# A change to a kernel

A Trainium2 kernel in raw Bass. Each change is traced through the code before it is run; then its result is given, and at the end why.

## The inputs

From the reference program:

~~~python
D_MODEL = 1024
BATCH = 1
SEQ = 512
DEPTH = 2
RET_HEADS = 4
RET_QK_DIM = D_MODEL // RET_HEADS
RET_V_DIM = 2 * RET_QK_DIM
RET_QK_W = RET_HEADS * RET_QK_DIM
RET_V_W = RET_HEADS * RET_V_DIM
RET_CHUNK = 128
ROPE_BASE = 10000.0
SB_HEADS = 16
SB_DIM = 64
SB_W = SB_HEADS * SB_DIM
SB_BLOCK = 128
D_FF = 4 * D_MODEL
N_MOD = 6
EPS = 1e-6
GN_EPS = 1e-5
IN_SPLITS = (RET_QK_W, RET_QK_W, RET_V_W, RET_V_W, SB_W, SB_W, SB_W, D_MODEL, D_MODEL)
IN_W = sum(IN_SPLITS)
kernel_name = "hybrid_retention_stickbreaking_gated_block"
_drawn_inputs = setup_inputs
def setup_inputs(seed: int = 0) -> dict:
    key = jax.random.key(seed)
    ks = jax.random.split(key, 16)
    f32 = jnp.float32
    def w(k, shape, fan_in):
        return jax.random.normal(k, shape, f32) * (fan_in ** -0.5)
    def gain(k, shape):
        return 1.0 + 0.02 * jax.random.normal(k, shape, f32)
    return {
        "x": jax.random.normal(ks[0], (BATCH, SEQ, D_MODEL), f32),
        "c": jax.random.normal(ks[1], (BATCH, D_MODEL), f32),
        "norm_mix_g": gain(ks[2], (DEPTH, D_MODEL)),
        "w_in": w(ks[3], (DEPTH, D_MODEL, IN_W), D_MODEL),
        "w_ret_out": w(ks[4], (DEPTH, RET_V_W, D_MODEL), RET_V_W),
        "w_sb_out": w(ks[5], (DEPTH, SB_W, D_MODEL), SB_W),
        "w_mix_out": w(ks[6], (DEPTH, D_MODEL, D_MODEL), D_MODEL),
        "norm_mlp_g": gain(ks[7], (DEPTH, D_MODEL)),
        "w_up": w(ks[8], (DEPTH, D_MODEL, D_FF), D_MODEL),
        "w_down": w(ks[9], (DEPTH, D_FF, D_MODEL), D_FF),
        "w_ada": w(ks[10], (DEPTH, D_MODEL, N_MOD * D_MODEL), D_MODEL),
        "b_ada": 0.02 * jax.random.normal(ks[11], (DEPTH, N_MOD * D_MODEL), f32),
        "final_g": gain(ks[12], (D_MODEL,)),
    }
def setup_inputs(seed=0):
    import zlib
    import numpy as np
    out = dict(_drawn_inputs(seed))
    spreads = {}
    factors = {'norm_mix_g': 3.283, 'norm_mlp_g': 2.876, 'final_g': 2.878}
    for name, (base, spread) in spreads.items():
        noise = np.random.default_rng([zlib.crc32(name.encode()), seed]).standard_normal(out[name].shape)
        drawn = base * np.exp(spread * noise) if base else spread * noise
        out[name] = __import__('jax').numpy.asarray(drawn.astype(out[name].dtype))
    for name, factor in factors.items():
        out[name] = (out[name] * factor).astype(out[name].dtype)
    return out
~~~

## The kernel

This version passes the check below. Parts that the changes do not touch are left out, as marked.

~~~python
import math
from contextlib import ExitStack
import numpy as np
import concourse.bass as bass
from concourse import mybir
P = 128
D = 1024
OUT_ORDER = [(t + 2 * pair, half) for pair in range(2) for half in range(2) for t in range(2)]
SEQ = 512
DEPTH = 2
KT = D // P
TB = SEQ // P
UNIT = 256
IN_W = 11264
RET_HEADS, RET_QK, RET_V = 4, 256, 512
SB_HEADS, SB_DIM = 16, 64
SB_GROUPS = SB_HEADS * SB_DIM // UNIT
# ... lines 18 to 24 left out
RET_LOOPS = RET_HEADS // 2
RET_PAIRS = 8
SB_FIRST = RET_LOOPS * RET_PAIRS * 2
SB_LOOP = SB_FIRST + 3
# ... lines 29 to 41 left out
ADA_BATCH = 4
# ... lines 43 to 49 left out
OFF = [0, 512, 1024, 896]
WID = [SEQ - P * j for j in range(TB)]
# ... lines 52 to 54 left out
HALVES = (slice(0, HALF), slice(HALF, SEQ))
NORM_STEPS = 2 * KT
BIG = 3.0e38
class Chain:
    def __init__(self, eng, sem):
        self.eng, self.sem, self.base, self.count = eng, sem, 0, 0
    def mark(self, ins):
        ins.then_inc(self.sem, 1)
        self.count += 1
    def settle(self):
        self.eng.wait_ge(self.sem, self.base + self.count)
    def link(self, ins):
        self.mark(ins)
        self.settle()
def hybrid_trunk(nc, x, c, norm_mix_g, w_in, w_ret_out, w_sb_out, w_mix_out, norm_mlp_g,
# ... lines 70 to 72 left out
    ds = bass.ds
    EXP_LN = "natural_log_exp_and_others"
    ctx = ExitStack()
    with ctx:
        def sb(name, shape, dt=f32):
            return ctx.enter_context(nc.sbuf_tensor(name, shape, dt))
        def sem(name):
            return ctx.enter_context(nc.semaphore(name))
        x_T = sb("x_T", [P, KT, SEQ])
        h_hi = sb("h_hi", [P, KT, SEQ], f32r)
        h_lo = sb("h_lo", [P, KT, SEQ], f32r)
        y_base = nc.sbuf_base
        y_hi = sb("y_hi", [P, KT, SEQ], f32r)
        y_lo = sb("y_lo", [P, KT, SEQ], f32r)
        first_y = nc.alloc_sbuf_tensor_at("first_y", [P, 2, KT, SEQ], f32, offset=y_base)
        ya = sb("ya", [P, KT, SEQ])
        w_raw = sb("w_raw", [P, 2, KT, UNIT])
        w_hi = sb("w_hi", [P, 4, KT, P], f32r)
        w_lo = sb("w_lo", [P, 4, KT, P], f32r)
        slab = sb("slab", [P, 4 * CAUSAL])
        WORK = 9216
# ... lines 94 to 99 stand in the diff
        upto = sb("upto", [P, P])
        before = sb("before", [P, P + 1])
        mod = sb("mod", [P, (DEPTH * MODS + 2) * KT])
        vecs = sb("vecs", [P, 6, KT])
        c_act = sb("c_act", [P, KT])
        one_c = sb("one_c", [P, 1])
        lane_c = sb("lane_c", [P, 1])
        n_scale = sb("n_scale", [P, 2 * DEPTH * KT])
        n_shift = sb("n_shift", [P, 2 * DEPTH * KT])
        eps_c = sb("eps_c", [P, 1])
        gn_eps_c = sb("gn_eps_c", [P, 1])
        def part(at, *shape):
            n = math.prod(shape)
            assert at + n <= WORK
            v = work[:, at:at + n]
            if len(shape) == 2:
                v = v.rearrange("p (a b) -> p a b", a=shape[0])
            if len(shape) == 3:
                v = v.rearrange("p (a b c) -> p a b c", a=shape[0], b=shape[1])
            return v
        row_sum = part(4096, 2, SEQ)
        c_lane = part(5120, KT, LANE)
        rows = part(8192, P)
        ada_raw = slab[:, 0:2 * KT * UNIT].rearrange("p (s k n) -> p s k n", s=2, k=KT)
        ada_sum = slab[:, 2 * KT * UNIT:(2 * KT + ADA_BATCH) * UNIT].rearrange("p (s n) -> p s n", s=ADA_BATCH)
        first_raw = (part(0, KT, SEQ), slab[:, 0:KT * SEQ].rearrange("p (k n) -> p k n", k=KT),
                     first_y[:, 0, :, :], first_y[:, 1, :, :])
        x_tok = ya[:, :, :].rearrange("p a b -> p (a b)").rearrange("p (t d) -> p t d", t=TB)
        qk = part(0, 4, SEQ)
        v_lo = y_lo[:, 4:8, :]
        g_ret = part(4096, TB, SEQ)
        p_ret = part(P_AT, CAUSAL)
        p_hi = y_hi[:, 4:8, :].rearrange("p a b -> p (a b)")[:, 0:CAUSAL]
        rope_t = part(8192, 2, SEQ)
        rot = part(7680, SEQ)
        gated_t = rot
        stats = sb("stats", [P, TB, 6])
        moments = sb("moments", [P, TB, 2])
# ... lines 138 to 145 stand in the diff
        gate_t = part(8704, SEQ)
        sg = part(0, KT, SEQ)
        merged_t = part(4096, 2, SEQ)
# ... lines 149 to 159 stand in the diff
        at_layer = (part(6144, 2, SEQ), part(7168, SEQ))
        at_mlp = (part(0, 2, SEQ), part(1024, SEQ))
        TAIL_BANKS = (4, 5)
        def rstd_of(t):
            return att[:, t, 0:HALF]
        def scaled(g):
            return att[:, 2 + g % 2, 0:HALF]
        def tail_late(j):
            return att[:, TAIL_BANKS[j], 0:HALF]
        def turned_out(t, half):
            return proj[:, half, :] if t == 0 else att[:, (2, 4, 0)[t - 1] + half, :]
# ... lines 171 to 173 left out
        ADA_BANK = RET_BANKS[2]
        def row_at(i):
            return OFF[TB - 1 - i]
        def row_wid(i):
            return P * (i + 1)
        def scores_of(a):
            return att_flat[:, 3 * a * SEQ:3 * a * SEQ + CAUSAL]
        rows_in, consts_in = sem("rows_in"), sem("consts_in")
        x_in, out_stored = sem("x_in"), sem("out_stored")
        first_in = [sem(f"first_in{i}") for i in range(FIRST_PAIRS)]
        ada_in = [sem("ada_in0"), sem("ada_in1")]
        ada_summed, ada_turned, ada_taken = sem("ada_summed"), sem("ada_turned"), sem("ada_taken")
        rows_done, rows_copied = sem("rows_done"), sem("rows_copied")
        first_turned, first_taken = sem("first_turned"), sem("first_taken")
        decay_in, rope_in = sem("decay_in"), sem("rope_in")
        raw_in = [sem("raw_in0"), sem("raw_in1")]
        consts_made, vecs_turned, vecs_ready = sem("consts_made"), sem("vecs_turned"), sem("vecs_ready")
        x_turned, x_ready, x_ready_dve = sem("x_turned"), sem("x_ready"), sem("x_ready_dve")
        c_sig, c_ready, c_spread, mods_ready = sem("c_sig"), sem("c_ready"), sem("c_spread"), sem("mods_ready")
        hi_ready, lo_ready = sem("hi_ready"), sem("lo_ready")
        proj_done = sem("proj_done")
        bank_free = [sem("bank_free0"), sem("bank_free1")]
        squared, sq_used, ms_done, rstd_ready = sem("squared"), sem("sq_used"), sem("ms_done"), sem("rstd_ready")
        x_normed, h_half, h_ready = sem("x_normed"), sem("h_half"), sem("h_ready")
        tail_done, tail_added = sem("tail_done"), sem("tail_added")
        qk_rotated = sem("qk_rotated")
        scores_done, probs_ready, ret_done = sem("scores_done"), sem("probs_ready"), sem("ret_done")
        v_half, probs_made, probs_half = sem("v_half"), sem("probs_made"), sem("probs_half")
        moments_ready, ret_rstd_ready, ret_normed = (
            sem("moments_ready"), sem("ret_rstd_ready"), sem("ret_normed"))
        ret_turned, ret_gated, sig_ready = sem("ret_turned"), sem("ret_gated"), sem("sig_ready")
# ... lines 205 to 211 stand in the diff
        y_turned, y_stored, y_stored_dve = (
            sem("y_turned"), sem("y_stored"), sem("y_stored_dve"))
        dve_own, act_own = sem("dve_own"), sem("act_own")
        def tiles(w):
            return w.rearrange("l (k p) n -> p l k n", p=P)
        win_v, wret_v, wsb_v, wmix_v, wup_v, wdown_v, wada_v = map(
            tiles, (w_in, w_ret_out, w_sb_out, w_mix_out, w_up, w_down, w_ada))
        block = ctx.enter_context(nc.Block())
        @block.sync
        def _(sp):
# ... lines 222 to 224 left out
            def load_ada(layer, i, k):
                if k < ADA_BATCH:
                    src = wada_v[:, ds(layer, 1), :, ds((ADA_FIRST + k) * UNIT + i * (ADA_LOOP * UNIT), UNIT)]
                else:
                    src = wada_v[:, ds((layer + i) % DEPTH, 1), :, ds((i + 1) % RET_LOOPS * (ADA_LOOP * UNIT) + (k - ADA_BATCH) * UNIT, UNIT)]
# ... lines 230 to 235 left out
            for i in range(FIRST_PAIRS):
                for part_of in range(2):
                    col = part_of * D + i * UNIT
                    sp.dma_start(first_raw[i][:, :, part_of * UNIT:(part_of + 1) * UNIT],
                                 wada_v[:, 0:1, :, col:col + UNIT].rearrange("p l k n -> p (l k) n")).then_inc(first_in[i], 16)
                if i == 0:
                    load(0, 0, win_v[:, 0:1, :, RQ:RQ + UNIT])
            load(0, 1, win_v[:, 0:1, :, RK:RK + UNIT])
            for layer in range(DEPTH):
                l1 = ds(layer, 1)
# ... lines 246 to 284 left out
            sp.wait_ge(out_stored, 16 * TB)
        @block.gpsimd
        def _(pool):
# ... lines 288 to 303 left out
            pool.sem_inc(lo_ready, LO_CREDIT)
            with pool.Fori(0, UNITS // 2) as v:
                for s in range(4):
                    pool.wait_ge(hi_ready, 4 * v + s + 1)
                    for part_of in range(4):
                        ks = slice(2 * part_of, 2 * part_of + 2)
                        ins = pool.tensor_tensor(w_lo[:, s, ks, :], w_raw[:, s // 2, ks, P * (s % 2):P * (s % 2 + 1)],
                                                 w_hi[:, s, ks, :], ALU.subtract)
                    ins.then_inc(lo_ready, 1)
        @block.scalar
        def _(act):
# ... lines 315 to 329 left out
            for k in range(KT):
                if k % 2:
                    act.wait_ge(x_turned, k + 1)
                    act.activation(x_T[:, k, :], att[:, k % 6, :], ACT.Copy).then_inc(x_ready, 1)
# ... lines 334 to 337 left out
            def split_weights(pair, unit, j, part_of=None):
                s = unit % 2
                if part_of != 1:
                    act.wait_ge(raw_in[s], 16 * (pair + unit // 2 + 1))
                ks = slice(0, KT) if part_of is None else slice(KT // 2 * part_of, KT // 2 * (part_of + 1))
                ins = act.activation(w_hi[:, 2 * s + j, ks, :], w_raw[:, s, ks, P * j:P * (j + 1)], ACT.Copy)
                if part_of != 0:
                    ins.then_inc(hi_ready, 1)
            def products(pair, unit, j):
                act.wait_ge(proj_done, 4 * pair + 2 * unit + j + 1)
            def added(pair, unit, half):
                act.wait_ge(bank_free[half], 2 * pair + unit + 2)
            def root(n, t):
# ... lines 351 to 353 left out
                act.activation(rstd, rstd, ACT.Exp, scale=-0.5).then_inc(rstd_ready, 1)
            def copy_rows(i):
                act.wait_ge(rows_done, i + 1)
                act.activation(row_sum[:, i % 2, :], att[:, 4 + i % 2, :], ACT.Copy).then_inc(rows_copied, 1)
            def first_root():
                act.wait_ge(ms_done, 2)
                own.link(act.activation(att[:, 0, :], att[:, 0, :], ACT.Ln, bias=eps_c[:, :]))
                act.activation(att[:, 0, :], att[:, 0, :], ACT.Exp, scale=-0.5).then_inc(rstd_ready, 2)
# ... lines 362 to 366 left out
            def high_half(n, g):
# ... lines 368 to 371 left out
                act.activation(h_hi[:, k, HALVES[t]], scaled(g), ACT.Identity,
                               bias=n_shift[:, ds(KT * n + k, 1)]).then_inc(h_half, 1)
# ... lines 374 to 395 left out
            def sigmoid(dst, src):
                ins = act.activation(dst, src, ACT.Sigmoid)
                act.preload_act_table_set(EXP_LN)
                return ins
            for layer in range(DEPTH):
# ... lines 401 to 414 left out
                for i in range(RET_LOOPS):
                    pair = first + RET_PAIRS * i
                    for j in range(2):
                        head = 4 * layer + 2 * i + j
                        u = 6 * j
                        for unit in (u, u + 1):
                            for half in range(2):
                                products(pair, unit, half)
                                if unit == u and half == 0:
                                    act.dma_start(decay_t[:, :], decay[:, ds(2 * i + j, 1), :].rearrange("p a n -> p (a n)")
                                                  ).then_inc(decay_in, 16)
                                split_weights(pair, unit + 2, half)
                        for unit in (u + 2, u + 3):
                            for half in range(2):
                                products(pair, unit, half)
                                col = UNIT * (unit - u - 2)
                                act.activation(v_hi[:, 2 * half:2 * half + 2, col:col + UNIT],
                                               proj[:, half, :].rearrange("p (a n) -> p a n", a=2),
                                               ACT.Copy).then_inc(v_half, 1)
                            for half in range(2):
                                split_weights(pair, unit + 2, half)
                        for n, j in enumerate((0, 1, 3, 2)):
                            act.wait_ge(probs_made, 4 * head + n + 1)
                            act.activation(p_hi[:, OFF[j]:OFF[j] + WID[j]], p_ret[:, OFF[j]:OFF[j] + WID[j]],
                                           ACT.Copy).then_inc(probs_half, 1)
                        for n in range(4):
                            if n == 2:
                                act.preload_act_table_set(EXP_LN)
                                act.wait_ge(moments_ready, head + 1)
                                own.link(act.activation(ret_rstd[:, :], moments[:, :, 1], ACT.Ln, bias=gn_eps_c[:, :],
                                                        scale=1.0 / RET_V))
                                act.activation(ret_rstd[:, :], ret_rstd[:, :], ACT.Exp,
                                               scale=-0.5).then_inc(ret_rstd_ready, 1)
                            unit, half = u + 4 + n // 2, n % 2
                            products(pair, unit, half)
                            act.activation(g_ret[:, n, :], proj[:, half, :], ACT.Sigmoid).then_inc(sig_ready, 1)
                            split_weights(pair, unit + 2, half)
                        act.preload_act_table_set(EXP_LN)
                    for unit in range(12, 16):
# ... lines 454 to 470 stand in the diff
                    products(pair, unit, half)
                    sigmoid(dst, proj[:, half, :]).then_inc(done, 1)
                    split_weights(pair, unit + 2, half)
                def logs(n):
                    for a in range(2):
                        act.wait_ge(z_done, 2 * n + a + 1)
                        own.link(act.activation(terms[:, a, :], scores_of(a), ACT.Abs))
                        own.link(act.activation(terms[:, a, :], terms[:, a, :], ACT.Exp, scale=-1.0))
                        act.activation(terms[:, a, :], terms[:, a, :], ACT.Ln, bias=1.0).then_inc(log_ready, 1)
                def weights(n, a):
                    act.wait_ge(logits_ready, 2 * n + a + 1)
                    act.activation(logits[:, a, :], logits[:, a, :], ACT.Exp).then_inc(weights_exp, 1)
                def head_pair_out(n, tile):
# ... lines 484 to 496 stand in the diff
                    for half in range(2):
                        act.wait_ge(gate_used, 8 * layer + 2 * g + half + 1)
                        products(pair, at, half)
                        act.activation(gate_t, proj[:, half, :], ACT.Sigmoid).then_inc(bank_free[half], 1)
                        if half == 0:
                            split_weights(pair, at + 2, 0)
                    act.preload_act_table_set(EXP_LN)
# ... lines 504 to 516 stand in the diff
                        split_weights(pair, at + 4, 0)
                        products(pair, at + 2, 1)
                        act.activation(sg[:, 3, :], proj[:, 1, :], ACT.Sigmoid).then_inc(bank_free[1], 1)
                        act.preload_act_table_set(EXP_LN)
                        weights(n + 1, 0)
                        split_weights(pair, at + 4, 1)
                        weights(n + 1, 1)
                        gate(pair, at + 3, 0, sg[:, 4, :], bank_free[0])
                        gate(pair, at + 3, 1, sg[:, 5, :], bank_free[1])
                    else:
                        store_v(pair, at + 2, 0)
                        weights(n + 1, 0)
                        store_v(pair, at + 2, 1)
                        for half in range(2):
                            split_weights(pair, at + 4, half)
                        weights(n + 1, 1)
                        for half in range(2):
                            store_q(pair, at + 3, half)
                    head_pair_out(n + 1, ds(2 * g + 1, 1))
                for g in range(SB_GROUPS - 1):
                    group(first + 2 * g, g, SB_LOOP, False)
                group(first, SB_GROUPS - 1, SB_LAST, True)
                for half in range(2):
                    gate(first, GB_LAST, half, sg[:, 6 + half, :], bank_free[half])
                for m in range(4):
                    for half in range(2):
                        act.wait_ge(merged_sum, KT * layer + 2 * m + half + 1)
                        act.activation(h_hi[:, 2 * m + half, :], merged_t[:, half, :], ACT.Copy).then_inc(merged_half, 1)
                        split_weights(first, SB_OUT + m + 2, half)
                for m in range(3):
                    for half in range(2):
                        products(first, MIX + m, half)
                        split_weights(first, MIX + m + 2, half)
# ... lines 550 to 554 left out
                def up(pair, f):
                    for m in range(4):
                        for half in range(2):
                            k = 2 * m + half
                            products(pair, MLP + m, half)
                            act.activation(relu_t[:, half, :], proj[:, half, :], ACT.Relu).then_inc(bank_free[half], 1)
                            act.wait_ge(u_ready, KT * (4 * layer + f) + k + 1)
                            act.activation(y_hi[:, k, :], u_t[:, half, :], ACT.Copy).then_inc(u_half, 1)
# ... lines 563 to 583 left out
            for n, (t, half) in enumerate(OUT_ORDER):
                if n % 2 == 1:
                    act.wait_ge(y_turned, n + 1)
                    act.activation(x_tok[:, t, SEQ * half:SEQ * (half + 1)], turned_out(t, half), ACT.Copy).then_inc(y_stored, 1)
        @block.tensor
        def _(pe):
# ... lines 590 to 625 left out
            def first_products(ks):
                for j in range(2):
                    if ks[0] == 0:
                        pe.wait_ge(lo_ready, j + 1 + LO_CREDIT)
                        pe.wait_ge(bank_free[j], 1)
# ... lines 631 to 664 left out
            def half_unit(pair, unit, j, hi, lo, tile_ready=None, between=None):
                slot = 2 * (unit % 2) + j
                pe.wait_ge(lo_ready, 4 * pair + 2 * unit + j + 1 + LO_CREDIT)
                pe.wait_ge(bank_free[j], 2 * pair + unit + 1)
# ... lines 669 to 680 left out
            def first_unit(pair, unit, hi, lo, tile_ready, steps):
                k0 = 0
                for step in steps:
                    for j in range(2):
                        slot = 2 * (unit % 2) + j
                        if k0 == 0:
                            pe.wait_ge(lo_ready, 4 * pair + 2 * unit + j + 1 + LO_CREDIT)
                            pe.wait_ge(bank_free[j], 2 * pair + unit + 1)
# ... lines 689 to 697 left out
            def token_unit(pair, unit):
                slot = 2 * (unit % 2)
                pe.wait_ge(lo_ready, 4 * pair + 2 * unit + 2 + LO_CREDIT)
                for t in range(TB):
                    if t % 2 == 0:
                        pe.wait_ge(bank_free[t // 2], 2 * pair + unit + 1)
# ... lines 704 to 716 left out
            def tail_unit(n, pair, unit, hi, lo, buffers):
                for t in range(2):
                    for j in range(2):
                        slot = 2 * (unit % 2) + j
                        if t == 0:
                            pe.wait_ge(lo_ready, 4 * pair + 2 * unit + j + 1 + LO_CREDIT)
                            pe.wait_ge(bank_free[j], 2 * pair + unit + 1)
                        dst = proj[:, j, HALVES[0]] if t == 0 else tail_late(j)
# ... lines 725 to 731 left out
            def normed_unit(n, pair, unit, buffers):
                for t in range(2):
                    k0 = 0
                    for step in (1, 1, 1, 1, 1, 1, 1, 1) if t == 0 else (1, 1, 1, 1, 4):
                        for j in range(2):
                            slot = 2 * (unit % 2) + j
                            if t == k0 == 0:
                                pe.wait_ge(lo_ready, 4 * pair + 2 * unit + j + 1 + LO_CREDIT)
                                pe.wait_ge(bank_free[j], 2 * pair + unit + 1)
# ... lines 741 to 751 left out
            for layer in range(DEPTH):
                first = layer * LAYER_PAIRS
                for i in range(RET_LOOPS):
                    pair = first + RET_PAIRS * i
                    for h in range(2):
# ... lines 757 to 767 left out
                        for j in range(TB):
                            for half in range(2):
                                last = pe.matmul(att_flat[:, OFF[j]:OFF[j] + WID[j]],
                                                 qk[:, 2 + half, P * j:P * (j + 1)], qk[:, half, P * j:SEQ],
# ... lines 772 to 777 left out
                        pe.wait_ge(bank_free[1], 2 * pair + u + 5)
                        for t in range(TB):
# ... lines 780 to 783 left out
                            for j in range(t + 1):
                                at = OFF[j] + P * (t - j)
                                for n, (p, v) in enumerate(((p_hi, v_hi), (p_hi, v_lo), (p_lo, v_hi))):
# ... lines 787 to 790 left out
                        pe.wait_ge(ret_normed, 4 * head + TB)
                        for e in range(4):
                            for t in range(TB):
                                last = pe.transpose(att[:, TURNED_BANKS[e], P * t:P * (t + 1)],
                                                    qk[:, t, P * e:P * (e + 1)], ident[:, :])
                            last.then_inc(ret_turned, 1)
                        half_unit(pair, u + 5, 1, h_hi, h_lo)
                    def gated_ready(k):
                        pe.wait_ge(ret_gated, 4 * (4 * layer + 2 * i) + k + 1)
                    first_unit(pair, 12, y_hi, y_lo, gated_ready, (4, 4))
                    for m in range(1, 4):
                        whole_unit(pair, 12 + m, y_hi, y_lo)
# ... lines 803 to 820 stand in the diff
                        for i in range(j, TB):
                            at = 3 * a * SEQ + OFF[j] + P * (i - j)
                            last = pe.transpose(att_flat[:, at:at + P],
                                                logits[:, a, row_at(i) + P * j:row_at(i) + P * (j + 1)], ident[:, :])
                    last.then_inc(weights_turned, 1)
                def outputs(n, tile):
                    pe.wait_ge(weights_ready, 2 * n + 2)
                    for j in range(TB):
# ... lines 829 to 835 stand in the diff
                whole_unit(first, SB_FIRST, h_hi, h_lo)
                token_unit(first, SB_FIRST + 1)
# ... lines 838 to 844 stand in the diff
                    turn_weights(n, 0)
                    half_unit(pair, at + 1, 1, h_hi, h_lo, between=lambda: turn_weights(n, 1))
                    pe.wait_ge(v_now, SB_GROUPS * layer + g + 1)
                    outputs(n, 0)
                    scores(n + 1, 1)
                    if last:
                        whole_unit(pair, at + 2, h_hi, h_lo)
                    else:
                        token_unit(pair, at + 2)
                    half_unit(pair, at + 3, 0, h_hi, h_lo)
                    turn_weights(n + 1, 0)
                    half_unit(pair, at + 3, 1, h_hi, h_lo, between=lambda: turn_weights(n + 1, 1))
                    outputs(n + 1, 1)
                for g in range(SB_GROUPS - 1):
                    group(first + 2 * g, g, SB_LOOP, False)
                group(first, SB_GROUPS - 1, SB_LAST, True)
# ... lines 861 to 884 left out
            for i, (t, half) in enumerate(OUT_ORDER):
# ... lines 886 to 895 left out
        def _(dve):
# ... lines 897 to 900 left out
            for s in range(2):
                dve.sem_inc(bank_free[s], 1)
            dve.sem_inc(gate_used, 1)
            dve.sem_inc(sb_ready, 1)
# ... lines 905 to 911 left out
            dve.tensor_tensor(c_act[:, :], c_act[:, :], vecs[:, 0, :], ALU.mult).then_inc(c_ready, 1)
# ... lines 913 to 928 left out
            def weigh_rows(acc, raw, done):
                own.link(dve.tensor_scalar(acc, raw[:, 0, :], c_act[:, 0:1], None, ALU.mult))
                for k in range(1, KT):
                    ins = dve.scalar_tensor_tensor(acc, raw[:, k, :], c_act[:, k:k + 1], acc, ALU.mult, ALU.add)
                    if k < KT - 1:
                        own.link(ins)
                    else:
                        ins.then_inc(done, 1)
# ... lines 937 to 943 left out
            def take_first(i):
                dve.wait_ge(first_turned, i + 1)
                cols = slice(2 * i, 2 * i + 2)
                scale = mod[:, KT + 2 * i:KT + 2 * i + 2]
# ... lines 948 to 951 left out
            def first_scale(k):
# ... lines 953 to 956 left out
                dve.scalar_tensor_tensor(att[:, 2 + k % 2, :], x_T[:, k, :], n_scale[:, k:k + 1], att[:, 0, :],
                                         ALU.mult, ALU.mult).then_inc(x_normed, 2)
            def first_low(k):
                dve.wait_ge(h_half, 2 * (k + 1))
                dve.scalar_tensor_tensor(h_lo[:, k, :], att[:, 2 + k % 2, :], n_shift[:, k:k + 1], h_hi[:, k, :],
                                         ALU.add, ALU.subtract).then_inc(h_ready, 2)
# ... lines 963 to 971 left out
            def scale_and_shift(layer, which):
# ... lines 973 to 977 left out
                dve.tensor_copy(n_shift[:, ds(KT * n, KT)], mod[:, ds(shift, KT)]).then_inc(mods_ready, 1)
# ... lines 979 to 981 left out
            def take_ada(layer, i, batch):
# ... lines 983 to 985 left out
                ins = dve.tensor_tensor(mod[:, at], mod[:, at], att[:, ADA_BANK, 0:2 * ADA_BATCH], ALU.add)
                ins.then_inc(ada_taken, 1)
                dve.wait_ge(ada_taken, 6 * layer + 3 * i + batch + 1)
            def products(pair, unit, half):
                dve.wait_ge(proj_done, 4 * pair + 2 * unit + half + 1)
            def taken(pair, unit, half):
                dve.wait_ge(bank_free[half], 2 * pair + unit + 2)
            def free(ins, half):
                ins.then_inc(bank_free[half], 1)
# ... lines 995 to 998 left out
            def add_tail(n, j, t, pair, unit, gate_col):
# ... lines 1000 to 1003 left out
                else:
                    products(pair, unit, j)
                    dve.scalar_tensor_tensor(x, tail_late(j), gate, x, ALU.mult, ALU.add).then_inc(tail_added, 1)
            def scale_step(n, g):
# ... lines 1008 to 1012 left out
                dve.scalar_tensor_tensor(scaled(g), x_T[:, k, HALVES[t]], n_scale[:, ds(KT * n + k, 1)],
                                         rstd_of(t), ALU.mult, ALU.mult).then_inc(x_normed, 1)
            def low_step(n, g):
                k, t = g % KT, g // KT
                dve.wait_ge(h_half, NORM_STEPS * n + g + 1)
                dve.scalar_tensor_tensor(h_lo[:, k, HALVES[t]], scaled(g), n_shift[:, ds(KT * n + k, 1)],
                                         h_hi[:, k, HALVES[t]], ALU.add, ALU.subtract).then_inc(h_ready, 1)
# ... lines 1020 to 1028 left out
            def norm_tail(n, pair, unit, gate_col, buffers, last=False):
# ... lines 1030 to 1038 left out
                else:
                    for g in range(NORM_STEPS):
# ... lines 1041 to 1043 left out
                        dve.scalar_tensor_tensor(y_T[:, k, HALVES[t]], x_T[:, k, HALVES[t]], vecs[:, 5, k:k + 1],
                                                 rstd_of(t), ALU.mult, ALU.mult).then_inc(x_normed, 1)
                        if g in between:
                            between[g]()
            for layer in range(DEPTH):
                first = layer * LAYER_PAIRS
                dve.sem_inc(ada_summed, ADA_CREDIT)
                for i in range(RET_LOOPS):
                    pair = first + RET_PAIRS * i
                    for h in range(2):
                        head = 4 * layer + 2 * i + h
                        u = 6 * h
                        def low_v(n):
                            half, col = n % 2, UNIT * (n // 2)
# ... lines 1058 to 1062 left out
                        for n in range(2):
# ... lines 1064 to 1071 left out
                            dve.wait_ge(bank_free[1], 2 * pair + u + n + 2)
# ... lines 1073 to 1080 left out
                        for j in (0, 1, 3, 2):
                            dve.tensor_tensor(p_ret[:, OFF[j]:OFF[j] + WID[j]], att_flat[:, OFF[j]:OFF[j] + WID[j]],
                                              decay_t[:, 0:WID[j]], ALU.mult).then_inc(probs_made, 1)
                        for n, j in enumerate((0, 1, 3, 2)):
                            dve.wait_ge(probs_half, 4 * head + n + 1)
                            ins = dve.tensor_tensor(p_lo[:, OFF[j]:OFF[j] + WID[j]], p_ret[:, OFF[j]:OFF[j] + WID[j]],
                                                    p_hi[:, OFF[j]:OFF[j] + WID[j]], ALU.subtract)
                        ins.then_inc(probs_ready, 1)
# ... lines 1089 to 1112 left out
                        for t in range(TB):
                            dve.tensor_scalar(qk[:, t, :], att[:, RET_BANKS[t], :], moments[:, t, 0:1],
                                              ret_rstd[:, t:t + 1], ALU.subtract, ALU.mult).then_inc(ret_normed, 1)
                        silu(2)
                        taken(pair, u + 5, 0)
                        for e in range(4):
                            if e == 3:
                                silu(3)
                                taken(pair, u + 5, 1)
                            dve.wait_ge(ret_turned, 4 * head + e + 1)
                            own.link(dve.tensor_tensor(gated_t, g_ret[:, e, :], att[:, TURNED_BANKS[e], :], ALU.mult))
                            own.link(dve.tensor_copy(y_hi[:, 4 * h + e, :], gated_t))
                            dve.tensor_tensor(y_lo[:, 4 * h + e, :], gated_t, y_hi[:, 4 * h + e, :],
                                              ALU.subtract).then_inc(ret_gated, 1)
                            dve.wait_ge(ret_gated, 4 * head + e + 1)
                    for m in range(4):
                        for half in range(2):
                            products(pair, 12 + m, half)
                            k = 2 * m + half
                            free(dve.tensor_tensor(ya[:, k, :], ya[:, k, :], proj[:, half, :], ALU.add), half)
# ... lines 1133 to 1136 left out
                def make_tables():
                    own.mark(dve.memset(causal_t, BIG))
                    own.link(dve.memset(carry_t, 1.0))
                    for i in range(TB):
                        own.mark(dve.tensor_copy(causal_t[:, OFF[i]:OFF[i] + P], upto[:, :]))
                        diag = row_at(i) + P * i
                        edge = 0 if i == 0 else 1
                        own.mark(dve.tensor_copy(carry_t[:, diag - edge:diag + P], before[:, 1 - edge:]))
                    own.settle()
                def log_weights(n, a):
                    dve.wait_ge(log_ready, 2 * n + a + 1)
                    own.link(dve.scalar_tensor_tensor(terms[:, a, :], scores_of(a), 0.0, terms[:, a, :],
                                                      ALU.max, ALU.add))
                    own.link(dve.tensor_tensor_scan(logits[:, a, ::-1], carry_t[:, ::-1], terms[:, a, ::-1],
# ... lines 1151 to 1179 stand in the diff
                        log_weights(n, half)
# ... lines 1181 to 1193 stand in the diff
                for g in range(SB_GROUPS - 1):
                    group(first + 2 * g, g, SB_LOOP, False)
                group(first, SB_GROUPS - 1, SB_LAST, True)
                gates = MODS * KT * layer
                for m in range(7):
                    for half in range(2):
                        k = 2 * (m % 4) + half
                        if m < 4:
                            products(first, SB_OUT + m, half)
                            free(dve.tensor_tensor(merged_t[:, half, :], proj[:, half, :], sg[:, k, :], ALU.mult), half)
                            taken(first, SB_OUT + m, half)
# ... lines 1205 to 1207 left out
                            dve.tensor_tensor(h_lo[:, k, :], merged_t[:, half, :], h_hi[:, k, :],
                                              ALU.subtract).then_inc(merged_ready, 1)
# ... lines 1210 to 1213 left out
                def quarter(pair, f, last):
                    for m in range(4):
                        for half in range(2):
# ... lines 1217 to 1220 left out
                            taken(pair, MLP + m, half)
                            dve.tensor_tensor(u_t[:, half, :], relu_t[:, half, :], relu_t[:, half, :],
                                              ALU.mult).then_inc(u_ready, 1)
                            dve.wait_ge(u_half, n + 1)
                            dve.tensor_tensor(y_lo[:, k, :], u_t[:, half, :], y_hi[:, k, :],
                                              ALU.subtract).then_inc(u_split, 1)
# ... lines 1227 to 1237 left out
            for n, (t, half) in enumerate(OUT_ORDER):
                if n % 2 == 0:
                    dve.wait_ge(y_turned, n + 1)
                    dve.tensor_copy(x_tok[:, t, SEQ * half:SEQ * (half + 1)], turned_out(t, half)).then_inc(y_stored_dve, 1)
def rope_tables():
    half = RET_QK // 2
# ... lines 1244 to 1266 left out
~~~

## The check

Each version is built for the chip and then run in the instruction-level simulator with its race detector on. The run must end, and the outputs must be finite and agree with the reference within bounds. A version can fail by a data race, a semaphore race, a deadlock, NaN or inf, wrong values, a read of memory that it has not written, or a refusal by the build. The simulator fills memory that was never written with NaN and refuses most reads of bytes that still belong to an earlier tile.

## Change 1, to the kernel above

~~~diff
--- before.py
+++ after.py
@@ -94,6 +94,9 @@
         work_base = nc.sbuf_base
         work = sb("work", [P, WORK])
         v_hi = nc.alloc_sbuf_tensor_at("v_hi", [P, TB, RET_V], f32r, offset=work_base + 4 * V_AT)
+        k_hi, k_lo, q_hi, q_lo = (
+            nc.alloc_sbuf_tensor_at(name, [P, 2, SEQ], f32r, offset=work_base + 4 * (1024 + 1024 * i))
+            for i, name in enumerate(("k_hi", "k_lo", "q_hi", "q_lo")))
         p_lo = nc.alloc_sbuf_tensor_at("p_lo", [P, CAUSAL], f32r, offset=work_base + 4 * P_AT)
         ident = sb("ident", [P, P])
         ones = sb("ones", [P, P])
@@ -138,8 +141,7 @@
         mean_diff = sb("mean_diff", [P, TB])
         ret_rstd = sb("ret_rstd", [P, TB])
         decay_t = sb("decay_t", [P, SEQ])
-        sb_next = part(0, 3, 1024)
-        sb_now = part(3072, 3, 1024)
+        v_next, v_sb = (part(at, TB, UNIT) for at in (0, 5120))
         terms = part(6144, 2, CAUSAL)
         causal_t, carry_t = slab[:, 0:CAUSAL], slab[:, CAUSAL:2 * CAUSAL]
         logits = slab[:, 2 * CAUSAL:4 * CAUSAL].rearrange("p (a n) -> p a n", a=2)
@@ -149,11 +151,6 @@
         relu_t = part(0, 2, SEQ)
         u_t = part(1024, 2, SEQ)
         y_T = part(2048, KT, SEQ)
-        now_k, now_v, now_q = 0, 1, 2
-        def tile2(buf, i):
-            return buf[:, i, :].rearrange("p (a t) -> p a t", a=2)
-        def blocks(buf, i):
-            return buf[:, i, :].rearrange("p (s d) -> p s d", s=TB)
         proj = ctx.enter_context(nc.psum_tensor("proj", [P, 2, SEQ], f32))
         att = ctx.enter_context(nc.psum_tensor("att", [P, 6, SEQ], f32))
         att_flat = att[:, :, :].rearrange("p b n -> p (b n)")
@@ -205,7 +202,8 @@
         z_done, log_ready, logits_ready = sem("z_done"), sem("log_ready"), sem("logits_ready")
         weights_exp, weights_turned, weights_ready = sem("weights_exp"), sem("weights_turned"), sem("weights_ready")
         sb_done, sb_half, sb_ready = sem("sb_done"), sem("sb_half"), sem("sb_ready")
-        qk_now, v_now = sem("qk_now"), sem("v_now")
+        k_half, q_half, k_split, q_split = sem("k_half"), sem("q_half"), sem("k_split"), sem("q_split")
+        v_now = sem("v_now")
         gate_used, merged_sum, merged_half, merged_ready = (
             sem("gate_used"), sem("merged_sum"), sem("merged_half"), sem("merged_ready"))
         u_ready, u_half, u_split = sem("u_ready"), sem("u_half"), sem("u_split")
@@ -454,17 +452,17 @@
                         for half in range(2):
                             products(pair, unit, half)
                             split_weights(pair, unit + 2, half)
-                def store_feature(pair, unit, half, dst, scale=1.0):
+                def store_k(pair, unit, half):
                     products(pair, unit, half)
-                    act.activation(dst, proj[:, half, :], ACT.Copy, scale=scale).then_inc(bank_free[half], 1)
+                    act.activation(k_hi[:, half, :], proj[:, half, :], ACT.Copy).then_inc(k_half, 1)
+                def store_q(pair, unit, half):
+                    products(pair, unit, half)
+                    act.activation(q_hi[:, half, :], proj[:, half, :], ACT.Copy,
+                                   scale=SB_DIM ** -0.5).then_inc(q_half, 1)
                     split_weights(pair, unit + 2, half)
-                def store_k(pair, unit, half, to=sb_next):
-                    store_feature(pair, unit, half, tile2(to, now_k)[:, half, :])
-                def store_q(pair, unit, half, to=sb_next):
-                    store_feature(pair, unit, half, tile2(to, now_q)[:, half, :], SB_DIM ** -0.5)
-                def store_v(pair, unit, half, to=sb_next):
+                def store_v(pair, unit, half, to=v_next):
                     products(pair, unit, half)
-                    act.activation(blocks(to, now_v)[:, 2 * half:2 * half + 2, :],
+                    act.activation(to[:, 2 * half:2 * half + 2, :],
                                    proj[:, half, :].rearrange("p (a n) -> p a n", a=2),
                                    ACT.Copy).then_inc(bank_free[half], 1)
                 def gate(pair, unit, half, dst, done):
@@ -484,13 +482,14 @@
                     act.wait_ge(sb_done, n + 1)
                     act.activation(y_hi[:, tile, :], att[:, SB_OUT_BANK:SB_OUT_BANK + 1, :], ACT.Copy).then_inc(sb_half, 1)
                 for half in range(2):
-                    store_k(first, SB_FIRST, half, sb_now)
+                    store_k(first, SB_FIRST, half)
+                    split_weights(first, SB_FIRST + 2, half)
                 for half in range(2):
-                    store_v(first, SB_FIRST + 1, half, sb_now)
+                    store_v(first, SB_FIRST + 1, half, v_sb)
                 for half in range(2):
                     split_weights(first, SB_FIRST + 3, half)
                 for half in range(2):
-                    store_q(first, SB_FIRST + 2, half, sb_now)
+                    store_q(first, SB_FIRST + 2, half)
                 def group(pair, g, at, last):
                     n = 8 * layer + 2 * g
                     logs(n)
@@ -504,13 +503,19 @@
                     weights(n, 0)
                     split_weights(pair, at + 2, 1)
                     weights(n, 1)
-                    for half in range(2):
-                        if last:
+                    if last:
+                        for half in range(2):
                             gate(pair, at + 1, half, sg[:, half, :], bank_free[half])
-                        else:
-                            store_k(pair, at + 1, half)
-                    head_pair_out(n, ds(2 * g, 1))
-                    logs(n + 1)
+                        head_pair_out(n, ds(2 * g, 1))
+                        logs(n + 1)
+                    else:
+                        store_k(pair, at + 1, 0)
+                        split_weights(pair, at + 3, 0)
+                        head_pair_out(n, ds(2 * g, 1))
+                        act.wait_ge(z_done, 2 * (n + 1) + 2)
+                        store_k(pair, at + 1, 1)
+                        logs(n + 1)
+                        split_weights(pair, at + 3, 1)
                     if last:
                         products(pair, at + 2, 0)
                         act.activation(sg[:, 2, :], proj[:, 0, :], ACT.Sigmoid).then_inc(bank_free[0], 1)
@@ -803,18 +808,20 @@
                     if has_ada(layer, i, 2):
                         turn_ada(layer, i, 2)
                 def scores(n, tile):
+                    pe.wait_ge(k_split, n + 1)
+                    pe.wait_ge(q_split, n + 1)
                     for i in (3, 2, 1, 0):
                         if i == 1:
                             pe.wait_ge(sb_ready, n + 1)
-                        for a in range(2):
-                            r = slice(SB_DIM * a, SB_DIM * (a + 1))
-                            at = 3 * a * SEQ + row_at(i)
-                            last = pe.matmul(att_flat[:, at:at + row_wid(i)],
-                                             tile2(sb_now, now_q)[r, tile, P * i:P * (i + 1)],
-                                             tile2(sb_now, now_k)[r, tile, 0:row_wid(i)],
-                                             start=i > 0, stop=True, skip_group_check=True)
-                            if i == 0:
-                                last.then_inc(z_done, 1)
+                        for m, (q, k) in enumerate(((q_hi, k_hi), (q_hi, k_lo), (q_lo, k_hi))):
+                            for a in range(2):
+                                r = slice(SB_DIM * a, SB_DIM * (a + 1))
+                                at = 3 * a * SEQ + row_at(i)
+                                last = pe.matmul(att_flat[:, at:at + row_wid(i)],
+                                                 q[r, tile, P * i:P * (i + 1)], k[r, tile, 0:row_wid(i)],
+                                                 start=i > 0 and m == 0, stop=True, skip_group_check=True)
+                                if i == 0 and m == 2:
+                                    last.then_inc(z_done, 1)
                 def turn_weights(n, a):
                     pe.wait_ge(weights_exp, 2 * n + a + 1)
                     for j in range(TB):
@@ -829,7 +836,7 @@
                         for a in range(2):
                             col = 2 * SB_DIM * tile + SB_DIM * a
                             last = pe.matmul(att[SB_DIM * a:SB_DIM * (a + 1), SB_OUT_BANK, P * j:SEQ],
-                                             blocks(sb_now, now_v)[:, j, col:col + SB_DIM],
+                                             v_sb[:, j, col:col + SB_DIM],
                                              terms[:, a, OFF[j]:OFF[j] + WID[j]],
                                              start=j == 0, stop=j == TB - 1, skip_group_check=True)
                     last.then_inc(sb_done, 1)
@@ -838,7 +845,6 @@
                 whole_unit(first, SB_FIRST + 2, h_hi, h_lo)
                 def group(pair, g, at, last):
                     n = 8 * layer + 2 * g
-                    pe.wait_ge(qk_now, SB_GROUPS * layer + g + 1)
                     scores(n, 0)
                     whole_unit(pair, at, h_hi, h_lo)
                     half_unit(pair, at + 1, 0, h_hi, h_lo)
@@ -1151,29 +1157,34 @@
                                                     0.0, ALU.mult, ALU.add))
                     dve.tensor_tensor(logits[:, a, :], scores_of(a), logits[:, a, :],
                                       ALU.subtract).then_inc(logits_ready, 1)
-                def mask_weights(n):
-                    for a in range(2):
-                        dve.wait_ge(weights_turned, 2 * n + a + 1)
-                        dve.tensor_tensor(terms[:, a, :], scores_of(a), causal_t, ALU.min).then_inc(weights_ready, 1)
+                def mask_weights(n, a):
+                    dve.wait_ge(weights_turned, 2 * n + a + 1)
+                    dve.tensor_tensor(terms[:, a, :], scores_of(a), causal_t, ALU.min).then_inc(weights_ready, 1)
                 def low_output(n, tile):
                     dve.wait_ge(sb_half, n + 1)
                     dve.tensor_tensor(y_lo[:, tile, :], att[:, SB_OUT_BANK:SB_OUT_BANK + 1, :], y_hi[:, tile, :],
                                       ALU.subtract).then_inc(sb_ready, 1)
-                def take_qk(pair, unit):
-                    taken(pair, unit, 1)
-                    for part_of in (now_k, now_q):
-                        ins = dve.tensor_copy(sb_now[:, part_of, :], sb_next[:, part_of, :])
-                    ins.then_inc(qk_now, 1)
+                def low_k(n):
+                    dve.wait_ge(k_half, n + 1)
+                    free(dve.tensor_tensor(k_lo[:, n % 2, :], proj[:, n % 2, :], k_hi[:, n % 2, :],
+                                           ALU.subtract), n % 2)
+                    dve.sem_inc(k_split, 1)
+                def low_q(n):
+                    dve.wait_ge(q_half, n + 1)
+                    free(dve.scalar_tensor_tensor(q_lo[:, n % 2, :], proj[:, n % 2, :], SB_DIM ** -0.5,
+                                                  q_hi[:, n % 2, :], ALU.mult, ALU.subtract), n % 2)
+                    dve.sem_inc(q_split, 1)
                 def take_v():
-                    dve.tensor_copy(sb_now[:, now_v, :], sb_next[:, now_v, :]).then_inc(v_now, 1)
+                    dve.tensor_copy(v_sb, v_next).then_inc(v_now, 1)
                 scale_and_shift(layer, 1)
                 if layer < DEPTH - 1:
                     scale_and_shift(layer + 1, 0)
                 for half in range(2):
-                    taken(first, SB_FIRST + 2, half)
-                dve.sem_inc(qk_now, 1)
+                    low_k(8 * layer + half)
                 dve.sem_inc(v_now, 1)
                 make_tables()
+                for half in range(2):
+                    low_q(8 * layer + half)
                 def group(pair, g, at, last):
                     n = 8 * layer + 2 * g
                     for half in range(2):
@@ -1181,13 +1192,21 @@
                         taken(pair, at, half)
                         dve.tensor_tensor(ya[:, ds(2 * g + half, 1), :], ya[:, ds(2 * g + half, 1), :],
                                           gate_t.rearrange("p (a n) -> p a n", a=1), ALU.mult).then_inc(gate_used, 1)
-                    mask_weights(n)
+                    mask_weights(n, 0)
+                    if not last:
+                        low_k(n + 2)
+                    mask_weights(n, 1)
                     low_output(n, ds(2 * g, 1))
+                    if not last:
+                        low_k(n + 3)
                     for a in range(2):
                         log_weights(n + 1, a)
-                    mask_weights(n + 1)
+                    mask_weights(n + 1, 0)
                     if not last:
-                        take_qk(pair, at + 3)
+                        low_q(n + 2)
+                    mask_weights(n + 1, 1)
+                    if not last:
+                        low_q(n + 3)
                     low_output(n + 1, ds(2 * g + 1, 1))
                     if not last:
                         take_v()
~~~

### Trace

1. The diff, hunk by hunk.
- Lines 94 on: four f32r tensors `[P, 2, SEQ]` over `work`: `k_hi` elements 1024–2047, `k_lo` 2048–3071, `q_hi` 3072–4095, `q_lo` 4096–5119.
- Lines 138 on: `sb_next`/`sb_now` give way to `v_next` (0–1023) and `v_sb` (5120–6143).
- Lines 149 on: `tile2` and `blocks` go.
- Lines 205 on: `qk_now` goes; `k_half`, `q_half`, `k_split`, `q_split` come.
- Lines 454 on: ScalarE `store_k`/`store_q` write `k_hi`/`q_hi`, incrementing `k_half`/`q_half` instead of `bank_free`.
- Lines 484 on: the prologue uses them, with `split_weights` explicit.
- Lines 504 on: the ScalarE group is reordered and gains `act.wait_ge(z_done, 2 * (n + 1) + 2)`.
- Lines 803 on: `scores` waits on `k_split`/`q_split` and issues three matmul passes.
- Lines 829 and 838 on: `outputs` reads `v_sb`; the `qk_now` wait goes.
- Lines 1151 on: `mask_weights` per head; `low_k`/`low_q` write the low parts, free the bank, then `dve.sem_inc`; `take_qk` goes.
- Lines 1181 on: `low_k`/`low_q` are placed in the VectorE group.

2. Layout. The six ranges tile 0–6143 without overlap, and `terms` starts at 6144. No allocation grows. Offsets are multiples of 4 bytes. `sg = part(0, KT, SEQ)` covers 0–4095, so `sg[:, 0:2]` is `v_next`, `sg[:, 2:4]` is `k_hi`, `sg[:, 4:6]` is `k_lo` and `sg[:, 6:8]` is `q_hi`.

3. Counts. In layer 0, `k_half` gets 2 in the prologue and 2 in each of groups 0–2 (SB_GROUPS = 4), total 8. `low_k` runs for n = 0,1, then n+2 and n+3 = 2,3 / 4,5 / 6,7. The same holds for q. Layer 1 starts at n = 8 with every counter at 8. `scores(7, 1)` needs `k_split` ≥ 8, and it is reached. Each k or q half still yields exactly one `bank_free` increment, now from VectorE. `store_k` lost its inner split; the prologue calls it for SB_FIRST+2 and the group for at+3, which is the old unit+2. `hi_ready` order per unit is still half 0, then half 1.

4. Can the new waits cycle? Group 0, n = 0, on PE: `half_unit(at+1, 0)`, `turn_weights(0,0)`, `half_unit(at+1, 1)`, `outputs(0,0)`, `scores(1,1)`, `token_unit(at+2)`.
- VectorE `low_k(2)` needs `k_half` ≥ 3, from `store_k(at+1, 0)`, which needs only `half_unit(at+1, 0)` and follows `weights(0,1)`.
- `mask_weights(0,1)` then gives `weights_ready` 2, releasing `outputs(0,0)`. `head_pair_out(0)` and `low_output(0)` follow, and `sb_ready` reaches 2 for the `i == 1` wait in `scores(1,1)`.
- `scores(1,1)` needs `k_split` ≥ 2 and `q_split` ≥ 2, both from the prologue. It raises `z_done` to 4, which is the new ScalarE wait 2·1+2.
- `store_k(at+1, 1)` then `low_k(3)` free bank 1, which `token_unit(at+2)` needs at t = 2. PE has already passed `scores(1,1)` by then.
- `low_q(2)` needs `half_unit(at+3, 0)`; its weights come from `split_weights(at+3, 0)`, issued before the `z_done` wait. The split of (at+3, 1) follows `logs(1)` and precedes PE's need.
Every wait resolves from an earlier step of the chain.

5. Overwriting single-buffered k and q. `store_k(at+1, 0)` rewrites `k_hi[:, 0]`, last read by `scores(n, 0)`; ScalarE waited `z_done` ≥ 2n+2 in `logs(n)`. The increment sits on the final matmul, and the Trainium skill's page "PSUM — Partial Sum Buffer" states that matmuls start and complete in program order. `k_hi[:, 1]` is guarded by the new `z_done` wait. `store_q(at+3, ·)` follows `logs(n+1)`. `k_lo` and `q_lo` writes inherit this through `k_half`/`q_half`. In the last group `sg[:, 2]` onward is written after `logs(7)`, when all score reads are complete. These overwrites are ordered.

6. PSUM flags in `scores`. With `row_at` = OFF[3−i]: i=3 writes 0–511 (bank 0), i=2 writes 512–895 (bank 1), i=1 writes 1024–1279 (bank 2), i=0 writes 896–1023 (bank 1). For a=1 these are banks 3, 4, 5, 4. For i>0, m=0 starts the group and m=1,2 add. For i=0, the bits of columns 896–1023 were cleared by the i=2 start, so m=0 overwrites and m=1,2 add. The a=0 and a=1 row tiles never share a bank. The sum hi·hi + hi·lo + lo·hi is formed correctly, and `q_lo` is `proj * 0.125 - q_hi`, matching the scaled `q_hi`.

7. Operands. `low_k` reads one PSUM input and one SBUF input and writes f32r in SBUF, the form of the existing `y_lo` subtraction. The ScalarE read of the bank precedes the VectorE read through `k_half`. The score matmuls take f32r slices starting at partition 0 or 64 for both operands, so the row tile is consistent. For f32r at K = 64 the Trainium skill does not say more.

8. Who orders the write of `k_lo` and `q_lo` before PE reads them? `low_q` issues `scalar_tensor_tensor(q_lo[...])` with its completion attached to `bank_free` by `free`, then `dve.sem_inc(q_split, 1)` as a separate instruction. The page "VectorE: DVE Perf Modes" of the Trainium skill lists a semaphore op among instructions the sequencer handles alone. The PSUM page states that the sequencer waits only for earlier instructions to be dispatched, not completed, so a trailing increment is no completion signal. Hence `k_split` and `q_split` announce issue, not landing. The old `dve.sem_inc(qk_now, 1)` followed `taken(...)` waits on the completed ScalarE writes that it announced; these follow VectorE's own writes, with no wait on them.

9. Is another edge present? `scores(0, 0)` waits on `k_split` ≥ 1, `q_split` ≥ 1 and, at i=1, `sb_ready`.
- `k_lo[:, 0]` in the prologue: `token_unit(SB_FIRST+1)` waits `bank_free[0]` ≥ 2·pair+unit+1, which counts the free by `low_k(0)`. That write is covered, and bank 1 likewise.
- `q_lo[:, 0]`: `low_q(0)` frees unit SB_FIRST+2. PE's wait for that free is in the next unit, `whole_unit(pair, at)`, which comes after `scores(0, 0)`. The `sb_ready` ≥ 1 wait is met by the initial credit and lies after i=3 anyway.
So the m=2 matmul at i=3, reading `q_lo[0:64, 0, 384:512]`, has no completion edge from the write. It recurs in every group: `low_q(2)` frees unit at+3 half 0, and PE's waits before `scores(2, 0)` are `weights_ready` from `mask_weights(1,1)`, a later VectorE instruction that may cover it, but the prologue case has no such instruction.

10. Removed waits. `take_qk` carried `taken(pair, at+3, 1)`. `take_v` reads `v_next`; `low_q(n+3)` waits on `q_half` from a later ScalarE activation than `store_v`, and `mask_weights` depends on `weights(n+1, 1)`, also later. Its write to `v_sb` follows `low_output(n+1)`, hence `outputs(n+1)`. The prologue `dve.sem_inc(v_now, 1)` no longer follows the ScalarE `store_v`, but PE's `bank_free` waits for unit SB_FIRST+2 cover `v_sb`. `make_tables` overwrites `slab` after `low_k` instead of after `taken`; the last readers of `slab` are in lines left out.

11. Weighing. Counts, cycles, layout and PSUM flags hold. The fault is structural and present on every schedule: the first `scores` call of layer 0 reads `q_lo[:, 0]` with only a sequencer increment between it and the VectorE write. Each `q_split` wait is met by one defined increment, so this is unordered memory access rather than an ambiguous wait. The forecast is a data race on `q_lo` between VectorE and TensorE.

Verdict before the run: it fails with a data race (chance of passing: 14 in 100).

### Result

The version failed with a data race.

~~~text
RaceCondition: Single-core race (core 0)
READ(q_lo_54) without proper synchronization with prior op WRITE(q_lo_54) which is DVE instruction #500, but this READ is only synchronized with DVE instructions through #499.
Prior Instruction I-16744 : DVE TensorScalarPtr wait:S[q_half]>=1 out=[dt.float32r@q_lo_54_set:[[1024, 128], [1, 512]]] in=[dt.float32@proj_set:[[1024, 128], [1, 512]], 0.125, dt.float32r@q_hi_53_set:[[1024, 128], [1, 512]]] op0=AluOpType.mult reverse0=False op1=AluOpType.subtract reverse1=False apply_transpose=False is_tensor_scalar_addr=False is_scalar_tensor_tensor=True is_tensor_tensor_scan=False negate_second_output=False  update:S[bank_free0]++1
Current Instruction I-5496 :  PE Matmult out=[dt.float32@att_set:[[3072, 128], [1, 512]]] in=[dt.float32r@k_hi_51_set:[[1024, 64], [1, 512]], dt.float32r@q_lo_54_set+384:[[1024, 64], [1, 128]]] start_tensor_calc=False stop_tensor_calc=True tile_size=(64, 128) tile_position=(0, 0) 
~~~

## Trying a fix

Steps 8 and 9 found this: DVE #500 (I-16744) is `low_q(0)`, signalling completion only on `bank_free0`, and PE I-5496 is the `m == 2`, `i == 3` matmul at `q_lo_54_set+384`. Completion must reach `q_split`; `low_k` has the same slip and is mended too.

~~~diff
--- before.py
+++ after.py
@@ -1167,12 +1167,14 @@
                 def low_k(n):
                     dve.wait_ge(k_half, n + 1)
-                    free(dve.tensor_tensor(k_lo[:, n % 2, :], proj[:, n % 2, :], k_hi[:, n % 2, :],
-                                           ALU.subtract), n % 2)
-                    dve.sem_inc(k_split, 1)
+                    dve.tensor_tensor(k_lo[:, n % 2, :], proj[:, n % 2, :], k_hi[:, n % 2, :],
+                                      ALU.subtract).then_inc(k_split, 1)
+                    dve.wait_ge(k_split, n + 1)
+                    dve.sem_inc(bank_free[n % 2], 1)
                 def low_q(n):
                     dve.wait_ge(q_half, n + 1)
-                    free(dve.scalar_tensor_tensor(q_lo[:, n % 2, :], proj[:, n % 2, :], SB_DIM ** -0.5,
-                                                  q_hi[:, n % 2, :], ALU.mult, ALU.subtract), n % 2)
-                    dve.sem_inc(q_split, 1)
+                    dve.scalar_tensor_tensor(q_lo[:, n % 2, :], proj[:, n % 2, :], SB_DIM ** -0.5,
+                                             q_hi[:, n % 2, :], ALU.mult, ALU.subtract).then_inc(q_split, 1)
+                    dve.wait_ge(q_split, n + 1)
+                    dve.sem_inc(bank_free[n % 2], 1)
                 def take_v():
                     dve.tensor_copy(v_sb, v_next).then_inc(v_now, 1)
~~~

Each low part now raises its split count on completion. VectorE waits for that count before it frees the bank, so both signals follow the write, and every semaphore total is unchanged. The added waits depend only on the instruction just issued, so they close no cycle. The remaining risk is a second race hidden by the first, most likely in the reused `work` or `slab` ranges, where some readers are left out. Chance of passing: 84 in 100.

The patched version passed the check.

The patched version passed in the build and simulator; it was not run on a chip. The patch cures the fault: `k_split` and `q_split` now rise when the write completes. In exchange, VectorE waits there for its own write before it goes on, and raises `bank_free` with a separate instruction after that wait. The `low_k` hunk was not tested alone: in the prologue, step 9 had found `k_lo` already covered by `bank_free`. No other place to mend shows.

## Why change 1 failed

The rule is from the Trainium skill's page "PSUM — Partial Sum Buffer": semaphore ops are sequencer-only, and the sequencer waits for earlier instructions to be dispatched, not completed. Before the change, `dve.sem_inc(qk_now, 1)` was safe because `taken(first, SB_FIRST + 2, half)` had already waited for ScalarE's completed writes. By that page, a chip could read stale `q_lo`; not run there.

The trace in hindsight. The forecast before the run was right, and steps 8 and 9 decided it. One remark is false: step 9's "It recurs in every group". Before `scores(n + 2, 0)` of the next group, TensorE waits in `outputs(n + 1, 1)` for the `weights_ready` of `mask_weights(n + 1, 1)`, which VectorE, a strict first-in first-out queue, runs after `low_q(n + 2)`. The uncovered read is in the first `scores` call after a prologue. Step 7's doubt on f32r matmuls with K = 64 is settled for the build and simulator: the patched version keeps them. The patched `q_split` covers the later groups directly as well. Step 10's `slab` readers and the waits inside `whole_unit` rested on left-out lines; the `bank_free` waits of `half_unit` and `token_unit` are printed. No second fault showed.

To carry over. When a change adds a semaphore to announce a buffer to another engine, check that the increment is attached to the writing instruction or to a later compute instruction of its engine, or follows a wait on its completion or an explicit drain of its engine, or that another completion signal for which the reader waits covers the write, as `bank_free` covered `k_lo` in the prologue. A bare `sem_inc` after the write signals dispatch only.
